# A change to a kernel

A Trainium2 kernel in raw Bass. Each change is traced through the code before it is run; then its result is given, and at the end why.

## The inputs

From the reference program:

~~~python
D_MODEL = 1024
BATCH = 1
SEQ = 1024
DEPTH = 1
HEAD_DIM = 64
FOX_HEADS = 8
DIL_GROUPS = ((128, 1), (512, 4), (2048, 16))
DIL_HEADS_PER_GROUP = 4
DIL_HEADS = DIL_HEADS_PER_GROUP * len(DIL_GROUPS)
D_FF = 4 * D_MODEL
ROPE_THETA = 500000.0
ROPE_DIM = HEAD_DIM // 4
Q_BLOCK = 128
EPS = 1e-6
NEG_INF = -1e30
FOX_W = FOX_HEADS * HEAD_DIM
DIL_W = DIL_HEADS * HEAD_DIM
DIL_OUT_W = DIL_HEADS_PER_GROUP * HEAD_DIM
IN_SPLIT_SIZES = (FOX_W, FOX_W, FOX_W, FOX_HEADS, DIL_W, DIL_W, DIL_W, D_MODEL, D_MODEL)
D_IN = sum(IN_SPLIT_SIZES)
kernel_name = 'hybrid_fox_dilated_gated_block'
_drawn_inputs = setup_inputs
def setup_inputs(seed: int = 0) -> dict:
    key = jax.random.key(seed)
    ks = jax.random.split(key, 12)
    f32 = jnp.float32
    def nrm(k, shape, fan_in):
        return jax.random.normal(k, shape, f32) * (fan_in ** -0.5)
    return {
        'x': jax.random.normal(ks[0], (BATCH, SEQ, D_MODEL), f32),
        'norm_attn_g': 1.0 + 0.02 * jax.random.normal(ks[1], (DEPTH, D_MODEL), f32),
        'w_in': nrm(ks[2], (DEPTH, D_MODEL, D_IN), D_MODEL),
        'b_forget': 2.0 + 0.5 * jax.random.normal(ks[3], (DEPTH, FOX_HEADS), f32),
        'w_branch_a': nrm(ks[4], (DEPTH, FOX_W, D_MODEL), FOX_W),
        'w_branch_b': nrm(ks[5], (DEPTH, DIL_OUT_W, D_MODEL), DIL_OUT_W),
        'w_out': nrm(ks[6], (DEPTH, D_MODEL, D_MODEL), D_MODEL),
        'norm_mlp_g': 1.0 + 0.02 * jax.random.normal(ks[7], (DEPTH, D_MODEL), f32),
        'w_up': nrm(ks[8], (DEPTH, D_MODEL, D_FF), D_MODEL),
        'w_down': nrm(ks[9], (DEPTH, D_FF, D_MODEL), D_FF),
        'norm_final_g': 1.0 + 0.02 * jax.random.normal(ks[10], (D_MODEL,), f32),
    }
def setup_inputs(seed=0):
    import zlib
    import numpy as np
    out = dict(_drawn_inputs(seed))
    spreads = {}
    factors = {'norm_attn_g': 6.822, 'norm_mlp_g': 8.932, 'norm_final_g': 8.483}
    for name, (base, spread) in spreads.items():
        noise = np.random.default_rng([zlib.crc32(name.encode()), seed]).standard_normal(out[name].shape)
        drawn = base * np.exp(spread * noise) if base else spread * noise
        out[name] = __import__('jax').numpy.asarray(drawn.astype(out[name].dtype))
    for name, factor in factors.items():
        out[name] = (out[name] * factor).astype(out[name].dtype)
    return out
~~~

## The kernel

This version passes the check below. Parts that the changes do not touch are left out, as marked.

~~~python
from contextlib import ExitStack
import concourse.bass as bass
from concourse import mybir
ALU = mybir.AluOpType
ACT = mybir.ActivationFunctionType
BF16 = mybir.dt.bfloat16
F32 = mybir.dt.float32
F32R = mybir.dt.float32r
AX_X = mybir.AxisListType.X
P = 128
D = 1024
S = 1024
KC = D // P
HD = 64
HALF = 512
# ... lines 16 to 19 left out
DILATIONS = (1, 4, 16)
# ... lines 21 to 30 left out
N_DIL = 2 * len(DILATIONS)
N_FOX = FOX_HEADS // 2
N_GATE = KC
CH0 = 1
CH_OUT = CH0 + 3 * (N_DIL + N_FOX + N_GATE)
# ... lines 36 to 61 left out
A_FORMS = [(0, 0), (0, 1), (0, 2), (1, 0), (1, 1)]
for _n in range(1, UP):
    A_FORMS += [(_n + 1, 0), (_n, 2), (_n + 1, 1)]
A_FORMS += [(UP, 2)] + [(u, b) for u in range(UP + 1, N_FORM) for b in range(3)]
A_FORM = {x: i + 1 for i, x in enumerate(A_FORMS)}
H_FORMS = [(w, k) for k in range(3) for w in ("b11", "b21", "t2")]
H_FORMS += [("b11", 3), ("t13", 0), ("t13", 1), ("t13", 2), ("b21", 3), ("t2", 3), ("t13", 3), ("t4b", 0), ("t4b", 1),
            ("t4b", 2), ("t4b", 3)]
H_FORM = {x: i + 1 for i, x in enumerate(H_FORMS)}
Y_ORDER = (4, 5, 6, 7, 0, 1, 2, 3)
D_ORDER = (P1, P6, P2, P5, P7, P4, P3)
D_FORM = {(c, j): 7 * c + i + 1 for c in range(8) for i, j in enumerate(D_ORDER)}
FINAL = [x for n in range(NB - 4, NB + 1) for x in ((n - 1, "22"), (n - 1, "12"), (n - 1, "21"), (n, "11"))
         if NB - 4 <= x[0] < NB]
def final_events(n):
    return [i for i, (q, what) in enumerate(FINAL) if n == (q if what == "11" else q + 1)]
def dn_forms(n):
    early = {UP + 2: [(1, P6)], UP + 3: [(1, P2), (1, P5)], UP + 4: [(1, P7), (1, P4), (1, P3)]}
    if n in early:
        return early[n]
    c, pos = divmod(n - UP, 4)
    c += 1 if pos else 0
    if c < 2 or c > 7:
        return []
# ... lines 86 to 92 stand in the diff
def group_out(t, s):
    return next((g for g, steps in enumerate(group_steps(t)) if s - 1 in steps[-1:]), None)
ROTATE_OPS = {3: (0,), 4: (1,), 5: (2, 3), 6: (4, 5), 7: (6, 7), 9: (8,), 10: (9,), 11: (10, 11),
              12: (12, 13), 13: (14, 15)}
def dil_of(t):
    return DILATIONS[t // 2] if t < N_DIL else None
def query_tile(s):
    return 2 * (s // 4) + s % 2
def head_of(s):
    return s // 2 % 2
def block_keys(B):
    t, b = divmod(B, BLOCKS)
    keys = [[j for j, _ in key_tiles(t, b // 2 * 2 + e)] for e in range(2)]
    both = [j for j in keys[0] if j in keys[1]]
    order = [(j, (0, 1)) for j in both]
    order += [(j, (e,)) for e in range(2) for j in keys[e] if j not in both]
    return min(keys[0] + keys[1]), order
def key_tiles(t, i):
    dil = dil_of(t)
    if dil is None:
        return [(j, "causal" if j == i else None) for j in range(i + 1)]
    if dil == 16:
        return [(i, None)]
    if i % (8 // dil) == 0:
# ... lines 117 to 147 left out
def build(nc, x, g_attn, w_in, b_forget, w_branch, w_out, g_mlp, w_up, w_down, g_final, rope, f_rows, r_rows, x_mid, hidden, out):
# ... lines 149 to 155 left out
    with ExitStack() as ctx:
# ... lines 157 to 168 left out
        tmp = at("tmp", [P, 7, 1024], F32, 168)
# ... lines 170 to 208 left out
        PS = [ctx.enter_context(nc.psum_tensor(f"ps{i}", [P, 1024], F32)) for i in range(4)]
# ... lines 210 to 229 left out
        k_raw, v_raw = tmp[:, 4, :], tmp[:, 5, :]
        rope_c, rope_s = tmp[:, 0, :], tmp[:, 1, :]
# ... lines 232 to 240 left out
        def score_bias(G, n):
            t, s = divmod(G, STEPS)
# ... lines 243 to 247 left out
        stat_nat = tmp[:, 1, 0:192].rearrange("p (w x c) -> p w x c", w=2, c=4)
        neg_nat, sum_nat = (tmp[:, 1, 96 * w:96 * w + 96].rearrange("p (g c) -> p g c", g=3) for w in range(2))
        mix_e = tmp[:, 1, 192:288].rearrange("p (g c) -> p g c", g=3)
        mix_r = tmp[:, 1, 288:384].rearrange("p (g c) -> p g c", g=3)
        top = tmp[:, 1, 384:416]
        lrow = [tmp[0:8, 0, :], tmp[0:8, 1, :], tmp[0:8, 3, :]]
        inv_wide = tmp[:, 5, :]
        def stat(G, w):
            t, s = divmod(G, STEPS)
# ... lines 257 to 261 left out
        def q_raw(t):
            return tmp[:, 2 + t % 2, :]
        def probs(G):
            if G < STEPS * N_DIL:
                return tmp[:, 6, HALF + (G % 2) * 256:HALF + (G % 2 + 1) * 256]
            return tmp[:, G % 2, :]
        br_in = work[:, :].rearrange("p (s k c) -> p s k c", s=2, k=6)
        og = keep[:, 0:6144].rearrange("p (g c) -> p g c", g=3)
        ob = keep[:, 6144:8192]
        kp = keep[:, :].rearrange("p (k c) -> p k c", k=KC)
        gate0 = (tmp[:, 4, :], tmp[:, 2, :])
# ... lines 273 to 286 left out
        def h_tile(k, e):
            return kp[:, k + 4 * e, :] if (k, e) != (3, 1) else tmp[:, 2, :]
# ... lines 289 to 296 left out
        def a_block(q, what):
            if what in ("a11", "a12"):
                return a_raw_t[q % 2][0][:, ("a11", "a12").index(what), :]
            if what in ("s2", "s1"):
                return a_raw_t[q % 2][1][:, ("s2", "s1").index(what), :]
            return third_raw(q)[:, {"a21": 0, "s3": 0, "a22": 1, "s4": 2}[what], :]
        s1 = [kp[:, 0, left], kp[:, 0, right]]
# ... lines 304 to 311 left out
        def dn_tiles(n):
            pos = (n - UP) % 4
            first = pos // 2 * 4 + pos % 2
            return first, first + 2
        def dn_out(n, what):
            return kp[:, dn_tiles(n)[int(what[0]) - 1], (left, right)[int(what[1]) - 1]]
        def to_natural(g, copy, eng):
            eng.wait_ge(lt_done, g + 1)
            dst, src, dil = lrow[g], PS[g][0:8, :], DILATIONS[g]
            if dil > 1:
                dst = dst.rearrange("p (l r) -> p r l", r=dil)
                src = src.rearrange("p (r l) -> p r l", r=dil)
            copy(dst, src).then_inc(lt_out[g], 1)
# ... lines 325 to 385 left out
        spr_out = sem("spr_out")
        comb_ok = sem("comb_ok")
# ... lines 388 to 454 left out
        def _(sp):
            def load_chunk(slot, src, dst=None):
                dst = raw[slot][:, :] if dst is None else dst
                n = src.shape[1] * src.shape[2]
                sp.dma_start(dst[:, 0:n].rearrange("p (k c) -> p k c", k=src.shape[1]), src).then_inc(w_in_s[slot], 16)
# ... lines 460 to 481 left out
            sp.dma_start(tmp[:, 0:2, :], rope).then_inc(rope_in, 16)
            for c in range(2, CH_OUT):
                t, j = divmod(c - CH0, 3)
                t, j = {2: (MIX + 1, 0), 3: (MIX, 2), 4: (MIX + 1, 1)}.get(c - CH0 - 3 * MIX, (t, j))
# ... lines 486 to 489 left out
                if c == CH0 + 5:
# ... lines 491 to 498 left out
                if c == CH0 + 3 * MIX + 5:
# ... lines 500 to 502 left out
                f, rest = divmod(c - (CH0 + 3 * N_DIL + 9), 3)
                if rest == 0 and 0 <= f < N_FOX - 1:
                    spread_inverses(f)
            def xcol(n):
                m = OUT_ORDER[n]
                sp.dma_start(tmp[:, 2 + n % 2, :].rearrange("p (t c) -> p t c", t=8),
# ... lines 509 to 513 left out
            def load_a(q, what):
# ... lines 515 to 517 left out
                else:
                    c, g = divmod(q - UP, 2)
# ... lines 520 to 655 left out
            for n in range(UP + 3, NB):
                c, pos = divmod(n - UP, 4)
# ... lines 658 to 705 left out
        def _(pe):
# ... lines 707 to 749 left out
            def project(u, g, a, b):
                c = CH0 + 3 * u + g // 2
                cols = slice((g % 2) * HALF, (g % 2 + 1) * HALF)
                if a == 0:
                    after(pe, raw_out, 6 * u + g - (1 if u <= N_DIL and g else 0))
                    pe.wait_ge(w_lo, c + 1)
                for n in range(a, b):
                    k, (wp, mp) = n // 3, ((0, 0), (0, 1), (1, 0))[n % 3]
                    ins = pe.matmul(psp(u, g), wsp[c % 2][:, wp, k * P:(k + 1) * P], hspl[:, mp, k, cols],
                                    start=(n == 0), stop=(n == 23), skip_group_check=True)
                if b == 24:
                    ins.then_inc(w_used if g % 2 else half_done, 1)
            def project_part(G, part):
                t, s = divmod(G, STEPS)
                if t < MIX:
                    for g, steps in enumerate(group_steps(t)):
                        if s in steps:
                            per = 24 // len(steps)
                            a = (s - steps[0]) * per
                            project(t + 1, g, a + per * part // 3, a + per * (part + 1) // 3)
            def scores(G):
                t, s = divmod(G, STEPS)
# ... lines 772 to 775 left out
                if G == STEPS * N_DIL + 1:
                    pe.wait_ge(spr_out, 6)
# ... lines 778 to 811 left out
            def values(B):
                t, b = divmod(B, BLOCKS)
# ... lines 814 to 833 left out
            def mixer_steps(first, last):
                for G in range(first, last + 2):
# ... lines 836 to 839 left out
                    if first <= G - 1 < last:
# ... lines 841 to 845 left out
                    if G % 2 and first <= G - 3 < last:
                        if G % STEPS == 1 and first:
                            inverse_rows(G // STEPS - N_DIL - 1)
                        values((G - 3) // 2)
                    if G % STEPS == 1 and G < last:
                        value_transposes(G // STEPS)
            for g in range(6):
                project(0, g, 0, 24)
            pe.wait_ge(fz_ok, 1)
            mixer_steps(0, STEPS * N_DIL)
            project(N_DIL + 1, 0, 0, 8)
            pe.wait_ge(exp_done, STEPS * N_DIL)
            pe.wait_ge(pt_lo, STEPS * N_DIL)
            pe.wait_ge(on_done, BLOCKS * N_DIL)
            for g in range(3):
                for i in range(8):
                    ins = pe.transpose(PS[g][0:8, i * P:(i + 1) * P],
                                       dil_stat[:, 8 * g + i, :, :].rearrange("p w c -> p (w c)"), ident[:])
                ins.then_inc(lt_done, 1)
            project(N_DIL + 1, 0, 8, 16)
            for g in range(3):
                pe.wait_ge(lt_out[g], 1)
                for i in range(8):
                    ins = pe.transpose(pso[:, g * 64 + i * 8:g * 64 + i * 8 + 8], lrow[g][:, i * P:(i + 1) * P],
# ... lines 870 to 885 stand in the diff
                if n >= 2:
                    pe.wait_ge(spr_out, n - 1)
                for half in range(2):
                    cols = slice(half * HALF, (half + 1) * HALF)
                    ins = pe.matmul(PS[n % 2][:, cols], spread[0:8, pair, :], alpha_st[:, g, cols], start=True, stop=True)
                ins.then_inc(spr_done, 1)
            pe.wait_ge(spr_out, 5)
            mixer_steps(STEPS * N_DIL, STEPS * MIX)
            pe.wait_ge(exp_done, STEPS * MIX)
            pe.wait_ge(pt_lo, units_before(STEPS * MIX))
            pe.wait_ge(on_done, BLOCKS * MIX)
            def branches(c):
                split_products(PS[2], w_of(c), lambda part, k: br_in[:, part, k, :], 4)
                split_products(PS[3], lambda part, k: wsp[c % 2][:, part, (4 + k) * P:(5 + k) * P],
                               lambda part, k: br_in[:, part, 4 + k, :], 2).then_inc(w_used, 1)
            C = CH0 + 3 * MIX
            pe.wait_ge(w_lo, C + 3)
            split_products(PS[0], w_of(C + 2), h_at, KC).then_inc(w_used, 1)
            pe.wait_ge(w_lo, C + 4)
            pe.wait_ge(br_lo, 6)
            pe.wait_ge(raw_out, 6 * MIX + 4)
            branches(C + 3)
            pe.wait_ge(w_lo, C + 5)
            split_products(PS[1], w_of(C + 4), h_at, KC).then_inc(w_used, 1)
# ... lines 910 to 912 left out
            with pe.Fori(1, N_GATE // 2) as it:
                for n in range(6):
                    m, j = divmod(n, 3)
                    c = CH0 + 3 * MIX + n
# ... lines 917 to 924 left out
            def x_chunk(n):
# ... lines 926 to 930 left out
                for t in range(8):
                    ins = pe.transpose(PS[2 + n % 2][:, t * P:(t + 1) * P], tmp[:, 2 + n % 2, t * P:(t + 1) * P],
# ... lines 933 to 959 left out
            def mean_square():
                pe.wait_ge(acc_ok, KC + 1)
                pe.wait_ge(xres, KC)
                for i in range(8):
                    ins = pe.matmul(PS[2][:, i:i + 1], tmp[:, 1, i * P:(i + 1) * P], mean_w[:, 0:1], start=True, stop=True)
# ... lines 965 to 977 left out
            def product(n, j):
# ... lines 979 to 1010 left out
                first = j == P1 or j == P5 and n < UP + 4 or j == P2 and n < 2
                o = bank_b(n) if j == P2 else bank_c(n) if j == P5 else bank_e(n) if j == P3 else bank_a(n)
                ks = 2 if down else 4
                for k in range(ks):
# ... lines 1015 to 1017 left out
                    for m, (wp, mp) in enumerate(((0, 0), (0, 1), (1, 0))):
                        ins = pe.matmul(o, a_part(n, j, wp, k), b_block(n, j, mp, k), start=(first and k == 0 and m == 0),
# ... lines 1020 to 1046 left out
        def _(act):
            act.sem_inc(sig_ok, 1)
            chain = [0]
            def link(ins):
                chain[0] += 1
                ins.then_inc(achain, 1)
                act.wait_ge(achain, chain[0])
            def split_hi(c, wait=0):
                act.wait_ge(w_in_s[c % 2], 16 * (c // 2 + 1))
                after(act, w_used, c - 1)
                act.copy(wsp[c % 2][:, 0, :], raw[c % 2][:, :]).then_inc(w_hi, 1)
# ... lines 1058 to 1075 left out
            split_hi(0)
# ... lines 1077 to 1080 left out
            for c in range(4, KC):
                x_hi(0, c)
            square(6)
            square(7)
            root(1)
            split_hi(1)
            for c in range(KC):
                x_hi(1, c)
            act.wait_ge(consts, N_CONST)
            act.copy(spread[:], spread_f[:]).then_inc(spread_ok, 1)
            split_hi(2)
            act.wait_ge(fz_ok, 1)
            fz, fe = forget[:2]
            link(act.activation(fe, fz, ACT.Abs))
            link(act.activation(fe, fe, ACT.Exp, scale=-1.0))
            act.activation(fe, fe, ACT.Ln, bias=1.0).then_inc(fln_ok, 1)
            def group_wait(u, g):
                if g % 2:
                    act.wait_ge(w_used, CH0 + 3 * u + g // 2 + 1)
                else:
                    act.wait_ge(half_done, 3 * u + g // 2 + 1)
            def raw_evacuate(u, g):
                group_wait(u, g)
                if g == 0:
# ... lines 1105 to 1112 stand in the diff
                    if u < N_DIL:
                        act.wait_ge(roped, 16 * u + 16)
                half = g % 2
                if g < 4:
                    dst = (k_raw if g < 2 else q_raw(u))[:, half * HALF:(half + 1) * HALF]
                    src = psp(u, g)
                else:
                    d = dil_of(u) or 1
                    n = HALF // d
                    dst = v_raw.rearrange("p (r l) -> p r l", r=d)[:, :, half * n:(half + 1) * n]
                    src = psp(u, g).rearrange("p (l r) -> p r l", r=d)
                act.copy(dst, src).then_inc(raw_out, 1)
            def k_stack(u, h):
                act.wait_ge(raw_out, 6 * u + 2)
                if u < N_DIL:
                    act.wait_ge(roped, 16 * u + 8)
                after(act, qk_done, STEPS * (u - 1))
                row = 64 * h
                act.copy(ordered(k_st[u % 2][h][row:row + 64], u), natural(k_raw[row:row + 64], u)).then_inc(k_hi, 1)
            def query_hi(B, n):
                t, b = divmod(B, BLOCKS)
                if n == 0:
                    act.wait_ge(raw_out, 6 * t + 4)
                    if t < N_DIL:
                        act.wait_ge(roped, 16 * t + 16)
                    after(act, qk_done, 2 * B - 2)
                row = 64 * (b % 2)
                dst = row if n == 0 else 64 - row
                act.activation(pair_view(q_st(B)[dst:dst + 64, 0, :], t), pair_tokens(q_raw(t)[row:row + 64], t, b // 2),
                               ACT.Copy, scale=-QSCALE).then_inc(q_hi, 1)
            def values_hi(t):
                for bank in range(2):
                    act.wait_ge(vt_done, 2 * t + bank + 1)
                    after(act, pv_done, BLOCKS * t)
                    act.copy(v_part[0][:, 4 * bank:4 * bank + 4, :, :],
                             PS[2][:, bank * HALF:(bank + 1) * HALF].rearrange("p (t h d) -> p t h d", t=4, h=2)
                             ).then_inc(v_hi, 1)
            def exps(G):
                n = len(tiles_of(G))
                act.wait_ge(max_done, G + 1)
                after(act, tr_done, units_before(G - 1))
                act.activation(probs(G)[:, 0:n * P], psc[G % 2][:, 0:n * P], ACT.Exp,
# ... lines 1155 to 1161 stand in the diff
                    after(act, pv_done, G // 2 - 1)
                    act.copy(pt_tiles(G, 0, a, b),
                             PS[2][:, (u % 2) * HALF:(u % 2) * HALF + (b - a) * P].rearrange("p (j c) -> p j c", c=P)
                             ).then_inc(pt_hi, 1)
            def inverse_rows(f):
                act.wait_ge(pv_done, BLOCKS * (N_DIL + f + 1))
                after(act, inv_stored, 16 * f)
                act.copy(inv_rows[0:STEPS, :], inv_bank).then_inc(inv_out, 1)
            def out_part(B):
                row = 64 * (B % 2)
                act.wait_ge(pv_done, B + 1)
                after(act, on_done, B - 1)
                act.copy(o_part[row:row + 64, :], o_bank(B)[64 - row:P - row, :]).then_inc(op_done, 1)
            def mixer_steps(first, last):
                for G in range(first, last + 3):
                    t, s = divmod(G, STEPS)
                    if group_out(t, s) is not None and G < last:
                        raw_evacuate(t + 1, group_out(t, s))
                    if s == 0 and G > first:
                        raw_evacuate(t, 5 if t < MIX else 3)
                    if G % 2 == 0 and first <= G - 4 < last:
                        if s == 2 and first:
                            inverse_rows(t - N_DIL - 1)
                        out_part((G - 4) // 2)
                    if G < last:
                        exps(G)
                    if first <= G - 1 < last:
                        probs_hi(G - 1)
                    if G < last:
                        for B, n in query_ops(G):
                            query_hi(B, n)
                        if s == 1:
                            values_hi(t)
                        if s == (0 if t == N_DIL else 2):
                            split_hi(CH0 + 3 * t + 4)
                        if t == MIX - 1 and s == 9:
                            split_hi(CH0 + 3 * t + 5)
                        if t + 1 < MIX:
                            if s == 7:
                                split_hi(CH0 + 3 * t + 5)
                            if s in (8, 9):
                                k_stack(t + 1, s - 8)
                            if s == 13:
                                split_hi(CH0 + 3 * t + 6)
            raw_evacuate(0, 0)
            raw_evacuate(0, 1)
            split_hi(3)
            raw_evacuate(0, 2)
            k_stack(0, 0)
            k_stack(0, 1)
            raw_evacuate(0, 3)
            split_hi(4)
            raw_evacuate(0, 4)
            query_hi(0, 0)
            query_hi(0, 1)
            raw_evacuate(0, 5)
# ... lines 1218 to 1232 stand in the diff
            for k in BR_ORDER:
                src = keep[:, k * 1024:(k + 1) * 1024] if k < 4 else ob[:, (k - 4) * 1024:(k - 3) * 1024]
                if k < 4:
                    act.wait_ge(norm_ok, k + 1)
                act.copy(br_in[:, 0, k, :], src).then_inc(br_hi, 1)
            C = CH0 + 3 * MIX
            split_hi(C + 3)
            act.wait_ge(raw_out, 6 * MIX + 4)
            for x in gate0:
                act.activation(x, x, ACT.Sigmoid).then_inc(sig_ok, 1)
            for n, gate in ((2, 0), (3, None), (4, 1), (5, None)):
                act.wait_ge(w_used, C + n + 1)
                if gate is not None:
                    act.activation(tmp[:, gate, :], PS[gate][:], ACT.Sigmoid).then_inc(sig_ok, 1)
                split_hi(C + n + 2)
            def gates(it, last):
                for n in range(6):
                    m, j = divmod(n, 3)
                    c = CH0 + 3 * MIX + n
                    if j < 2:
                        act.wait_ge(w_used, it * 6 + (c + 1))
                        act.wait_ge(mixed_ok, it * 2 + m + PRIME)
                        act.activation(tmp[:, j, :], PS[j][:], ACT.Sigmoid).then_inc(sig_ok, 1)
                    if last and n == 5:
# ... lines 1257 to 1276 left out
            def square_mid(n):
# ... lines 1278 to 1281 left out
                act.activation(tmp[:, 0, :], kp[:, m, :], ACT.Square).then_inc(sq_ok, 1)
# ... lines 1283 to 1313 left out
            def copy_s1(q):
# ... lines 1315 to 1321 left out
                act.copy(s1[q] if q < 2 else bank_b(q), bank_a(q)).then_inc(s1_ok, 1)
# ... lines 1323 to 1355 left out
            for n in range(KC):
# ... lines 1357 to 1365 left out
                if n + 2 < KC:
                    split_hi(CH_OUT + n + 2)
# ... lines 1368 to 1463 left out
        def _(dve):
# ... lines 1465 to 1467 left out
            def link(ins):
                chain[0] += 1
                ins.then_inc(dchain, 1)
                dve.wait_ge(dchain, chain[0])
            def split_lo(c, half=None):
                cols = slice(0, 1024) if half is None else slice(half * HALF, (half + 1) * HALF)
                dve.wait_ge(w_hi, c + 1)
                ins = dve.tensor_tensor(wsp[c % 2][:, 1, cols], raw[c % 2][:, cols],
                                        wsp[c % 2][:, 0, cols].bitcast(F32), ALU.subtract)
                if half != 0:
                    ins.then_inc(w_lo, 1)
            for half in range(2):
                h4 = slice(4 * half, 4 * half + 4)
                dve.wait_ge(x_sq, 4 * half + 4)
                dve.tensor_scalar(xstat[:, h4], xstat[:, h4], 1.0 / D, EPS, ALU.mult, ALU.add).then_inc(x_st, 1)
# ... lines 1483 to 1485 left out
                for i in range(4):
                    t = 4 * half + i
                    dve.tensor_scalar(x_tile(t), x_tile(t), xrstd[:, t:t + 1], None, ALU.mult).then_inc(x_scaled, 1)
                if half == 0:
                    split_lo(0)
                else:
                    split_lo(1)
                for c in range(KC):
# ... lines 1494 to 1497 left out
                    dve.scalar_tensor_tensor(out=hspl[:, 1, c, cols], in0=bank, scalar=ga_g[:, c:c + 1],
                                             in1=hspl[:, 0, c, cols].bitcast(F32), op0=ALU.mult,
# ... lines 1500 to 1505 left out
            dve.tensor_scalar(fz, PS[2][0:H8, :], bfor[0:H8, :], None, ALU.add).then_inc(fz_ok, 1)
            split_lo(2)
            link(dve.memset(fo, 1.0))
            dve.wait_ge(fln_ok, 1)
            dve.wait_ge(fz_ok, 1)
            link(dve.scalar_tensor_tensor(out=fz, in0=fz, scalar=0.0, in1=fe, op0=ALU.min, op1=ALU.subtract))
            dve.tensor_tensor_scan(fc, fo, fz, 0.0, ALU.mult, ALU.add).then_inc(fcum_ok, 1)
            dve.wait_ge(consts, N_CONST)
            def rotate(u, which, half, n):
                cols = slice(half * HALF, (half + 1) * HALF)
                x = (k_raw, q_raw(u))[which][:, cols]
                other = v_raw[:, cols]
                if n == 0:
# ... lines 1519 to 1522 left out
                    ins = dve.stream_shuffle(other, x, swap)
                else:
                    dve.wait_ge(roped, 16 * u + 8 * which + 4 * half + n)
                    if n == 1:
                        ins = dve.tensor_tensor(x, x, rope_c[:, cols], ALU.mult)
                    elif n == 2:
                        ins = dve.tensor_tensor(other, other, rope_s[:, cols], ALU.mult)
                    else:
                        ins = dve.tensor_tensor(x, x, other, ALU.add)
# ... lines 1532 to 1537 left out
            def query_lo(B, n):
                t, b = divmod(B, BLOCKS)
                row = 64 * (b % 2)
                dst = row if n == 0 else 64 - row
                dve.wait_ge(q_hi, 2 * B + n + 1)
                dve.scalar_tensor_tensor(out=pair_view(q_st(B)[dst:dst + 64, 1, :], t),
                                         in0=pair_tokens(q_raw(t)[row:row + 64], t, b // 2), scalar=-QSCALE,
                                         in1=pair_view(q_st(B)[row:row + 64, 0, :].bitcast(F32), t),
                                         op0=ALU.mult, op1=ALU.subtract).then_inc(q_lo, 1)
# ... lines 1547 to 1552 left out
                                      ALU.subtract).then_inc(v_lo, 1)
            def maxes(G):
                n = len(tiles_of(G))
                dve.wait_ge(qk_done, G + 1)
                if G >= STEPS * N_DIL and G % STEPS == 0:
                    f = G // STEPS - N_DIL
                    dve.wait_ge(fbias_in[f % 2], 32 * (f // 2 + 1))
                sc = psc[G % 2][:, 0:n * P]
                dve.tensor_tensor_reduce(sc, sc, score_bias(G, n), 1.0, FMAX, ALU.add, ALU.min,
                                         stat(G, 0)).then_inc(max_done, 1)
            def probs_lo(G):
                for n, (a, b) in enumerate(units_of(G)):
                    u = units_before(G) + n
                    dve.wait_ge(pt_hi, u + 1)
                    dve.tensor_tensor(pt_tiles(G, 1, a, b),
                                      PS[2][:, (u % 2) * HALF:(u % 2) * HALF + (b - a) * P].rearrange("p (j c) -> p j c", c=P),
                                      pt_tiles(G, 0, a, b).bitcast(F32), ALU.subtract).then_inc(pt_lo, 1)
            def inverses(f):
                dve.wait_ge(exp_done, STEPS * (N_DIL + f + 1))
                cols = slice(f * STEPS, (f + 1) * STEPS)
                dve.reciprocal(rowinv[:, cols], fox_stat[:, 1, cols]).then_inc(inv_done, 1)
            def outs(B):
                t, b = divmod(B, BLOCKS)
                row = 64 * (b % 2)
                dst = og[:, t // 2, (t % 2) * 1024:(t % 2 + 1) * 1024] if t < N_DIL else keep[:, (t - N_DIL) * 1024:(t - N_DIL + 1) * 1024]
# ... lines 1578 to 1583 stand in the diff
                o = keep[:, f * 1024:(f + 1) * 1024]
                dve.tensor_tensor(o, o, inv_wide, ALU.mult).then_inc(norm_ok, 1)
            def side_work(G):
                t, s = divmod(G, STEPS)
                u = t + 1
                jobs = []
                if t == MIX - 1 and s == 10:
                    jobs += [lambda: split_lo(CH0 + 3 * t + 5, 0), lambda: split_lo(CH0 + 3 * t + 5, 1)]
                for s0, s1, c in ((1, 1, 3 * t + 4) if t == N_DIL else (3, 4, 3 * t + 4), (8, 8, 3 * t + 5),
                                  (14, 14, 3 * t + 6)):
                    if u < MIX or c == 3 * t + 4:
                        jobs += [lambda c=c: split_lo(CH0 + c, 0)] if s == s0 else []
# ... lines 1596 to 1601 stand in the diff
                    jobs += [lambda n=n: rotate(u, n // 8, n // 4 % 2, n % 4) for n in ROTATE_OPS.get(s, ())]
                return jobs
            def mixer_steps(first, last):
                for G in range(first, last + 3):
                    t, s = divmod(G, STEPS)
                    if G % 2 == 0 and first <= G - 4 < last:
                        outs((G - 4) // 2)
                    jobs = side_work(G) if G < last else []
                    if G < last:
                        maxes(G)
                    for job in jobs[:1]:
                        job()
                    if first <= G - 1 < last:
                        probs_lo(G - 1)
                        if first and G > first and s == 0:
                            inverses(t - N_DIL - 1)
                    if G < last:
                        for B, n in query_ops(G):
                            query_lo(B, n)
                    if s == 1 and G < last:
                        values_lo(t)
                    for job in jobs[1:]:
                        job()
            for n in range(8):
                rotate(0, 0, n // 4, n % 4)
            split_lo(3)
            k_stack(0, 0)
            k_stack(0, 1)
            for n in range(8):
                rotate(0, 1, n // 4, n % 4)
            split_lo(4)
            query_lo(0, 0)
            query_lo(0, 1)
            query_lo(1, 0)
            mixer_steps(0, STEPS * N_DIL)
            for g in (0, 2):
                to_natural(g, lambda dst, src: dve.tensor_copy(dst, src), dve)
            dve.wait_ge(ln_done, 1)
            link(dve.tensor_copy(stat_nat, pso[:, 0:192].rearrange("p (x w c) -> p w x c", w=2, c=4)))
            link(dve.tensor_tensor(top, neg_nat[:, 0, :], neg_nat[:, 1, :], ALU.min))
            link(dve.tensor_tensor(top, top, neg_nat[:, 2, :], ALU.min))
            for g in range(3):
                ins = dve.tensor_tensor(mix_e[:, g, :], top, neg_nat[:, g, :], ALU.subtract)
            ins.then_inc(lsub_ok, 1)
            dve.wait_ge(lexp_ok, 1)
            link(dve.tensor_tensor(mix_r, mix_e, sum_nat, ALU.mult))
            link(dve.tensor_tensor(top, mix_r[:, 0, :], mix_r[:, 1, :], ALU.add))
            link(dve.tensor_tensor(top, top, mix_r[:, 2, :], ALU.add))
            link(dve.reciprocal(top, top))
            for g in range(3):
                ins = dve.tensor_tensor(mix_e[:, g, :], mix_e[:, g, :], top, ALU.mult)
            ins.then_inc(alpha_f, 1)
            dve.wait_ge(alpha_f, 1)
            dve.wait_ge(alpha_hi, 1)
            dve.tensor_tensor(alpha_nat[:, :, :, 1, :], mix_e.rearrange("p g (i h) -> p g i h", i=8),
                              alpha_nat[:, :, :, 0, :].bitcast(F32), ALU.subtract).then_inc(alpha_lo, 1)
            dve.wait_ge(at_done, 3)
            dve.tensor_copy(alpha_st[:, 0, :], PS[0][0:8, :]).then_inc(alpha_row[0], 1)
            dve.wait_ge(on_done, BLOCKS * N_DIL)
# ... lines 1661 to 1676 stand in the diff
                if k == N_FOX - 1:
                    normalise(k)
                dve.wait_ge(br_hi, n + 1)
                dve.tensor_tensor(br_in[:, 1, k, :], src, br_in[:, 0, k, :].bitcast(F32), ALU.subtract).then_inc(br_lo, 1)
            C = CH0 + 3 * MIX
            split_lo(C + 3)
            for n in range(2, 6):
                if n in (3, 5):
                    m = n // 4
                    pair = (gate0, (tmp[:, 0, :], tmp[:, 1, :]))[m]
                    dve.wait_ge(w_used, C + n + 1)
                    dve.wait_ge(sig_ok, 2 * m + 2 + PRIME)
                    for a in range(2):
                        dve.tensor_tensor(pair[a], pair[a], PS[2 + a][:], ALU.mult).then_inc(gmul, 1)
                    dve.wait_ge(gmul, 2 * m + 2 + PRIME)
                    dve.tensor_tensor(kp[:, m, :], pair[0], pair[1], ALU.add).then_inc(mixed_ok, 1)
                split_lo(C + n + 2)
            def mixed_lo(c):
                dve.wait_ge(m_hi, c + 1)
                dve.tensor_tensor(hspl[:, 1, c, :], kp[:, c, :], hspl[:, 0, c, :].bitcast(F32), ALU.subtract).then_inc(m_lo, 1)
            def gates(it, last):
                for n in range(6):
                    m, j = divmod(n, 3)
                    c = CH0 + 3 * MIX + n
# ... lines 1701 to 1703 left out
                    if j == 2:
                        dve.wait_ge(w_used, it * 6 + (c + 1))
                        for a in range(2):
                            dve.wait_ge(sig_ok, it * 4 + (2 * m + a + 1) + PRIME)
                            dve.tensor_tensor(tmp[:, a, :], tmp[:, a, :], PS[2 + a][:], ALU.mult).then_inc(gmul, 1)
                        dve.wait_ge(gmul, it * 4 + (2 * m + 2) + PRIME)
                        a0 = it * 2048 + m * 1024
                        dve.tensor_tensor(keep[:, a0:a0 + 1024] if last else keep[:, bass.ds(a0, 1024)], tmp[:, 0, :], tmp[:, 1, :],
                                          ALU.add).then_inc(mixed_ok, 1)
# ... lines 1713 to 1719 left out
            def add(out, a, b, op=ALU.add):
                return dve.tensor_tensor(out, a, b, op)
            def sums(q, ops=(1, 2, 3, 4)):
                a = {x: a_block(q, x) for x in ("a11", "a12", "a21", "a22", "s1", "s2", "s3", "s4")}
                for i in ops:
                    if i == 1:
# ... lines 1726 to 1730 left out
                        ins = add(a["s1"], a["a21"], a["a22"])
                    elif i == 2:
                        dve.wait_ge(a_sum, 4 * q + 1)
                        ins = add(a["s3"], a["a11"], a["a21"], ALU.subtract)
                    elif i == 3:
                        ins = add(a["s2"], a["s1"], a["a11"], ALU.subtract)
                    else:
# ... lines 1738 to 1746 left out
                        ins = add(a["s4"], a["a12"], a["s2"], ALU.subtract)
# ... lines 1748 to 1754 left out
            def h_t2a(k):
                dve.wait_ge(h_scaled, 2 * k + 2)
                add(up_t2[:, 1, k, :], h_tile(k, 1)[:, right], h_tile(k, 0)[:, right], ALU.subtract).then_inc(h_sum, 1)
            def h_t2b(k):
                dve.wait_ge(h_sum, 5 * k + 1)
                add(up_t2[:, 1, k, :], up_t2[:, 1, k, :], h_tile(k, 0)[:, left]).then_inc(h_sum, 1)
            def h_t4(k):
                dve.wait_ge(hf_lo, H_FORM["b21", k])
                dve.wait_ge(h_sum, 5 * k + 2)
                add(h_tile(k, 1)[:, left], h_tile(k, 1)[:, left], up_t2[:, 1, k, :], ALU.subtract).then_inc(h_sum, 1)
            def h_t1(k):
# ... lines 1766 to 1768 left out
                add(t[:, left], t[:, right], t[:, left], ALU.subtract).then_inc(h_sum, 1)
            def h_t3(k):
                dve.wait_ge(h_sum, 5 * k + 4)
                t = h_tile(k, 0)
                add(t[:, right], h_tile(k, 1)[:, right], t[:, right], ALU.subtract).then_inc(h_sum, 1)
            def h_lo(what, k):
# ... lines 1775 to 1782 left out
                if what in ("t13", "t4b"):
                    e = ("t13", "t4b").index(what)
                    t = up_t4b[:, :, :, k, :].rearrange("p a s c -> p s a c") if e else up_t13[k]
                    ins = add(t[:, 1, :, :], h_tile(k, e).rearrange("p (a c) -> p a c", a=2), t[:, 0, :, :].bitcast(F32),
                              ALU.subtract)
                else:
                    ins = add(out[:, 1, k, :], src, out[:, 0, k, :].bitcast(F32), ALU.subtract)
                ins.then_inc(hf_lo, 1)
            def add_square(n):
                dve.wait_ge(sq_ok, n + 1)
                dve.wait_ge(acc_ok, n + 1)
                add(tmp[:, 1, :], tmp[:, 1, :], tmp[:, 0, :]).then_inc(acc_ok, 1)
            def residual(n):
# ... lines 1796 to 1798 left out
                add(kp[:, m, :], kp[:, m, :], PS[n % 2][:]).then_inc(resid, 1)
            dve.memset(tmp[:, 1, :], 0.0).then_inc(acc_ok, 1)
            for n in range(KC - 1):
# ... lines 1802 to 1816 left out
                if n + 2 < KC:
                    split_lo(CH_OUT + n + 2)
# ... lines 1819 to 1835 left out
            dve.tensor_scalar(xstat[:], PS[2][:, 0:8], EPS, None, ALU.add).then_inc(mean_eps, 1)
# ... lines 1837 to 1841 left out
            def up_r11(q):
# ... lines 1843 to 1850 left out
                if q < 2:
                    src = u11[q]
                    dve.wait_ge(s1_ok, q + 1)
                    add(src, bank_b(q), s1[q]).then_inc(c11_ok, 1)
                    dve.wait_ge(c11_ok, q + 1)
                dve.scalar_tensor_tensor(out=u11[q % 2], in0=src, scalar=0.0, in1=rstd_l,
                                         op0=ALU.max, op1=ALU.mult).then_inc(r11_ok, 1)
            def up_c22(q):
# ... lines 1859 to 1863 left out
                add(u22[q % 2], bank_c(q), s3).then_inc(c22_ok, 1)
            def up_r22(q):
                dve.wait_ge(c22_ok, q + 1)
                dve.scalar_tensor_tensor(out=u22[q % 2], in0=u22[q % 2], scalar=0.0, in1=rstd_r,
                                         op0=ALU.max, op1=ALU.mult).then_inc(r22_ok, 1)
            def up_r21(q):
# ... lines 1870 to 1875 left out
                dve.scalar_tensor_tensor(out=u21, in0=bank_a(q), scalar=0.0, in1=rstd_l,
                                         op0=ALU.max, op1=ALU.mult).then_inc(c21_ok, 1)
            def up_c12(q):
# ... lines 1879 to 1881 left out
                add(u12, bank_c(q), s2[q % 2]).then_inc(c12_ok, 1)
            def up_r12(q):
                dve.wait_ge(c12_ok, q + 1)
                dve.scalar_tensor_tensor(out=u12, in0=u12, scalar=0.0, in1=rstd_r,
                                         op0=ALU.max, op1=ALU.mult).then_inc(r12_ok, 1)
            def t_sums(q, ops=(1, 2, 3, 4)):
                for i in ops:
                    if i == 1:
# ... lines 1890 to 1892 left out
                        ins = add(t3, u22[q % 2], u12, ALU.subtract)
                    elif i == 2:
# ... lines 1895 to 1897 left out
                        ins = add(t2, t3, u11[q % 2])
                    elif i == 3:
                        ins = add(u12, u12, u11[q % 2], ALU.subtract)
                    else:
# ... lines 1902 to 1904 left out
                        ins = add(t4, u21, t2, ALU.subtract)
                    ins.then_inc(t_ok, 1)
            def dn_lo(c, j):
                dve.wait_ge(b_hi, D_FORM[c, j])
                add(dn_b[j][:, c % 2, 1, :, :], dn_raw[j][:, c % 2, 1, :, :], dn_b[j][:, c % 2, 0, :, :].bitcast(F32),
                    ALU.subtract).then_inc(b_lo, 1)
            def dn_add(n, what):
# ... lines 1912 to 1917 left out
                add(o, o, bank(n)).then_inc(signal, 1)
            def dn_last(n, what):
# ... lines 1920 to 1925 left out
                add(o, o, bank_c(n)).then_inc(fin12 if what == "12" else fin22, 1)
            def final_sum(i):
# ... lines 1928 to 1930 left out
                if i == 0:
                    dve.wait_ge(gfin_in, 16)
                    link(dve.memset(f_acc[:], 0.0))
                else:
                    dve.wait_ge(facc, i)
                add(f_acc[:, cols], f_acc[:, cols], f_sq[:, i % 4, :]).then_inc(facc, 1)
# ... lines 1937 to 2032 left out
            for part, tiles in enumerate(((4, 5), (6, 7, 0, 1, 2, 3))):
                cols = (slice(4, 8), slice(0, 4))[part]
                dve.wait_ge(fmean, part + 1)
                dve.tensor_scalar(xstat[:, cols], ps_bank(4 + part)[:, cols], EPS, None, ALU.add).then_inc(fmean_out, 1)
# ... lines 2037 to 2039 left out
                for i in tiles:
                    n = Y_ORDER.index(i)
                    dve.wait_ge(ft_done, n + 1)
                    dve.scalar_tensor_tensor(out=y_tile[i], in0=PS[(1, 3, 0)[n % 3]][:], scalar=xrstd[:, i:i + 1],
                                             in1=f_g[:], op0=ALU.mult, op1=ALU.mult).then_inc(y_ok, 1)
# ... lines 2045 to 2083 left out
~~~

## The check

Each version is built for the chip and then run in the instruction-level simulator with its race detector on. The run must end, and the outputs must be finite and agree with the reference within bounds. A version can fail by a data race, a semaphore race, a deadlock, NaN or inf, wrong values, a read of memory that it has not written, or a refusal by the build. The simulator fills memory that was never written with NaN and refuses most reads of bytes that still belong to an earlier tile. The race detector takes semaphore waits and drains, with what follows from them, as order. Queue order serves between TensorE's matmuls and transposes, except in the row-tile case below; on another engine it does not order a compute instruction's write after an earlier compute instruction's read, whatever the distance. It also counts as data races, when nothing orders them, two engines on one PSUM bank and 32-partition quadrant, reads included; two matmuls from different row tiles of one tiling mode into one bank and quadrant; and two Pool instructions in which different Q7 cores both read or both write the same 16 partitions, the cores being counted from each operand's start partition. A wait on an engine's compute instruction covers its earlier compute instructions. Most reads of SBUF or PSUM bytes last written under another tensor's name are refused, padding included.

## Change 1, to the kernel above

~~~diff
--- before.py
+++ after.py
@@ -86,7 +86,7 @@
     return [(c, j) for j in ((P3,), (P1, P6, P2), (P5,), (P7, P4))[pos]]
 def group_steps(t):
     if t == N_DIL:
-        return (), (), (2, 3, 4, 5), (6, 7, 8, 9), (10, 11, 12), (13, 14, 15)
+        return (), (), (), (0, 1, 2), (4, 5, 6, 7, 8, 9), (10, 11, 12, 13, 14, 15)
     if t == MIX - 1:
         return (0, 1, 2, 3), (4, 5, 6, 7), (8, 9, 10, 11), (12, 13, 14, 15)
     return (0, 1, 2), (3, 4, 5), (6, 7, 8), (9, 10, 11), (12, 13), (14, 15)
@@ -870,16 +870,18 @@
                                        ident[0:8, 0:8])
             ins.then_inc(ln_done, 1)
             project(N_DIL + 1, 0, 16, 24)
+            project(N_DIL + 1, 1, 0, 12)
             pe.wait_ge(alpha_lo, 1)
             for g in range(3):
                 for i in range(8):
                     ins = pe.transpose(PS[g][0:8, i * P:(i + 1) * P],
                                        alpha_nat[:, g, i, :, :].rearrange("p s h -> p (s h)").bitcast(F32), ident[:])
                 ins.then_inc(at_done, 1)
+            project(N_DIL + 1, 1, 12, 24)
             pe.wait_ge(spread_ok, 1)
             for n in range(6):
                 g, pair = divmod(n, 2)
-                project(N_DIL + 1, 1, 4 * n, 4 * n + 4)
+                project(N_DIL + 1, 2, 4 * n, 4 * n + 4)
                 pe.wait_ge(alpha_row[g], 1)
                 if n == 1:
                     pe.wait_ge(alpha_row[1], 1)
@@ -1105,8 +1107,6 @@
                     after(act, k_lo, 2 * u)
                 elif g == 2:
                     after(act, q_lo, 2 * BLOCKS * (u - 1))
-                    if u == N_DIL + 1:
-                        act.wait_ge(comb_ok, 1)
                 elif g == 4:
                     after(act, vt_done, 2 * u)
                     after(act, norm_ok, u - 1 - N_DIL)
@@ -1155,7 +1155,7 @@
                                bias=stat(G, 0), scale=-1.0, accum_out=stat(G, 1)).then_inc(exp_done, 1)
             def probs_hi(G):
                 if G // 2 == BLOCKS * N_DIL + 1:
-                    act.wait_ge(comb_ok, 1)
+                    act.wait_ge(comb_ok, 4)
                 for n, (a, b) in enumerate(units_of(G)):
                     u = units_before(G) + n
                     act.wait_ge(tr_done, u + 1)
@@ -1218,15 +1218,16 @@
             query_hi(1, 0)
             mixer_steps(0, STEPS * N_DIL)
             to_natural(1, lambda dst, src: act.copy(dst, src), act)
-            raw_evacuate(N_DIL + 1, 0)
             act.wait_ge(lsub_ok, 1)
             act.activation(mix_e, mix_e, ACT.Exp).then_inc(lexp_ok, 1)
+            raw_evacuate(N_DIL + 1, 0)
             act.wait_ge(alpha_f, 1)
             act.copy(alpha_nat[:, :, :, 0, :], mix_e.rearrange("p g (i h) -> p g i h", i=8)).then_inc(alpha_hi, 1)
             for g in (1, 2):
                 act.wait_ge(at_done, 3)
                 act.copy(alpha_st[:, g, :], PS[g][0:8, :]).then_inc(alpha_row[g], 1)
             raw_evacuate(N_DIL + 1, 1)
+            raw_evacuate(N_DIL + 1, 2)
             mixer_steps(STEPS * N_DIL, STEPS * MIX)
             act.wait_ge(pv_done, BLOCKS * MIX)
             act.wait_ge(on_done, BLOCKS * MIX)
@@ -1578,6 +1579,14 @@
                 dve.wait_ge(op_done, B + 1)
                 dve.tensor_tensor(pair_tokens(dst[row:row + 64], t, b // 2), pair_view(o_bank(B)[row:row + 64, :], t),
                                   pair_view(o_part[row:row + 64, :], t), ALU.add).then_inc(on_done, 1)
+            def merge(n):
+                g, pair = divmod(n, 2)
+                dst = ob[:, pair * 1024:(pair + 1) * 1024]
+                other = og[:, 0, pair * 1024:(pair + 1) * 1024] if g == 0 else dst
+                dve.wait_ge(spr_out, 6)
+                if g:
+                    dve.wait_ge(comb_ok, pair + 1)
+                dve.tensor_tensor(dst, other, og[:, g + 1, pair * 1024:(pair + 1) * 1024], ALU.add).then_inc(comb_ok, 1)
             def normalise(f):
                 dve.wait_ge(inv_in, 32 * (f + 1))
                 dve.wait_ge(on_done, BLOCKS * (N_DIL + f + 1))
@@ -1596,6 +1605,8 @@
                         jobs += [lambda c=c: split_lo(CH0 + c, 1)] if s == s1 else []
                 if u < MIX and s in (9, 15):
                     jobs.append(lambda: k_stack(u, (s - 9) // 6))
+                if t == N_DIL and s in (0, 1):
+                    jobs += [lambda: merge(2 * s), lambda: merge(2 * s + 1)]
                 if t > N_DIL and s == 11:
                     jobs.append(lambda: normalise(t - N_DIL - 1))
                 if u < N_DIL:
@@ -1661,16 +1672,8 @@
             for n in range(6):
                 g, pair = divmod(n, 2)
                 dve.wait_ge(spr_done, n + 1)
-                dst = ob[:, pair * 1024:(pair + 1) * 1024]
-                one = dst if g == 0 else tmp[:, 3, :]
-                dve.tensor_tensor(one, PS[pair][:], og[:, g, pair * 1024:(pair + 1) * 1024], ALU.mult).then_inc(spr_out, 1)
-                if g > 0:
-                    dve.wait_ge(spr_out, n + 1)
-                    ins = dve.tensor_tensor(dst, dst, one, ALU.add)
-                    if n < 5:
-                        link(ins)
-                    else:
-                        ins.then_inc(comb_ok, 1)
+                own = og[:, g, pair * 1024:(pair + 1) * 1024]
+                dve.tensor_tensor(own, PS[pair][:], own, ALU.mult).then_inc(spr_out, 1)
             mixer_steps(STEPS * N_DIL, STEPS * MIX)
             for n, k in enumerate(BR_ORDER):
                 src = keep[:, k * 1024:(k + 1) * 1024] if k < 4 else ob[:, (k - 4) * 1024:(k - 3) * 1024]
~~~

### Trace

1. Hunks in order.
   - `group_steps(N_DIL)`: group 2 of u=7 loses its mixer steps. Group 3 takes 0–2, group 4 takes 4–9, group 5 takes 10–15.
   - PE, between the mixers: `project(7, 1, ...)` is split 0–12 and 12–24 around the alpha transposes. The six spread trips now carry `project(7, 2, 4n, 4n+4)`.
   - ACT `raw_evacuate`: the `comb_ok` wait before writing `q_raw(7)` is removed.
   - ACT `probs_hi`: the `comb_ok` threshold goes from 1 to 4.
   - ACT main line: `raw_evacuate(7, 0)` moves below the Exp, and `raw_evacuate(7, 2)` is added before the second `mixer_steps`.
   - DVE: new `merge(n)`, adding og planes into `ob` and raising `comb_ok`.
   - DVE `side_work`: merges 0–3 are queued at t=6, s=0 and s=1.
   - DVE spread loop: the product goes in place into `og`; `tmp[:, 3, :]` and the adds disappear.

2. Constants. `DILATIONS` has three entries, so N_DIL = 6. FOX_HEADS = 8 gives N_FOX = 4, and `t == MIX - 1` is then t = 9. CH0 = 1. `divmod(G, STEPS)` with `fox_stat` columns and groups up to step 15 gives STEPS = 16, so the first mixer runs G up to 95 (t = 0..5) and the second starts at G = 96 with t = 6.

3. The moved `raw_evacuate(7, 0)`: can PE and ACT block each other there? PE's `project(7, 1, 0, 12)` waits `raw_out` >= 6*7+1 = 43. The count after u = 0..6 is 42, the last one coming from `if s == 0 and G > first` at G = 96. ACT first waits `lsub_ok`, which DVE raises after `ln_done`; PE raises `ln_done` before `project(7, 0, 16, 24)`. ACT then waits `half_done` >= 22, raised by that 16–24 part. So 43 is reached, and PE goes on to `alpha_lo`. DVE needs `lexp_ok`, which now comes before the evacuation, and ACT raises `alpha_hi` after it. That chain closes.

4. `project(7, 1, 12, 24)` follows the three `at_done` increments. It raises `w_used`. ACT passes `at_done` >= 3, copies alpha rows 1 and 2, and `raw_evacuate(7, 1)` waits `w_used` >= 1+21+0+1 = 23, which that project supplies. `raw_out` becomes 44. The alpha copies on ACT depend on nothing later than `at_done`, so this also closes.

5. The new `project(7, 2, 0, 4)` at n = 0. Here a = 0, so two waits run: `after(pe, raw_out, 6 * u + g - ...)` asks for 44 (u = 7 is above N_DIL, so nothing is subtracted), met in step 4. Then `pe.wait_ge(w_lo, c + 1)` with `c = CH0 + 3 * u + g // 2` = 1 + 21 + 1 = 23 asks for `w_lo` >= 24. Is chunk 23 split by then?

6. Count `w_lo`. It rises in `split_lo` once per chunk. The printed DVE prologue splits 0, 1, 2, 3, 4, giving 5. In the first mixer, `side_work` at each t gives `CH0 + 3t + 4`, `+5` and `+6`:
   - t = 0: chunks 5, 6, 7.
   - t = 3: chunks 14, 15, 16.
   - t = 5: chunks 20, 21, 22.

   The total is 23 when the first mixer ends. The tail trips G = 96..98 add none, because `jobs = side_work(G) if G < last else []`.

7. Where is chunk 23 split? 23 = CH0 + 3t + 4 needs t = 6. On DVE that is `(1, 1, 3 * t + 4) if t == N_DIL`, at G = 97 of the second mixer. `split_lo(23)` itself waits `w_hi` >= 24. On ACT it is `if s == (0 if t == N_DIL else 2): split_hi(CH0 + 3 * t + 4)`, at G = 96, under `if G < last`; with last = 96 in the first mixer this is false, so it belongs to the second call. The straight ACT code between the two mixers holds `to_natural`, Exp, evacuations and alpha copies, with no `split_hi`. The DVE code there has no `split_lo` in what is printed. The diff moves neither split.

   The earlier version did not need it sooner: group 2 of u = 7 began at step 2 of t = 6, after the splits at steps 0 and 1. Group 1, which the spread loop carried, uses chunk 22, already split.

8. Can ACT reach its second mixer anyway? The added `raw_evacuate(N_DIL + 1, 2)` stands in front of it. `group_wait(7, 2)` waits `half_done` >= 3*7 + 1 + 1 = 23. `half_done` counts even groups: 21 for u = 0..6, 22 from (7, 0), and 23 only when `project(7, 2, 20, 24)` finishes at n = 5. So ACT waits on PE.

9. Can DVE? Its loop waits `spr_done` >= 1 at n = 0. PE raises `spr_done` after the project call and the spread matmuls of that trip, so DVE waits on PE too. The cycle is: PE wants `w_lo` 24, DVE's `split_lo(23)` wants DVE past the spread loop and `w_hi` 24, `w_hi` 24 wants ACT past `half_done` 23, and both want PE. The value cannot come from the load side: SP's DMAs raise `w_in_s`, not `w_lo`.

10. Correction check on the count: might an extra `w_lo` come from the half form? `if half != 0` raises it only for half 1 or None, so two half jobs give one increment. At t < 9 each chunk has one half-0 and one half-1 job; at s0 = 3, s1 = 4 they fall on different steps. The total of 23 stands, and it agrees with `w_hi` from ACT: 0–4, then 5–22.

11. Remaining places. Group 3 at steps 0–2 of t = 6 also uses chunk 23, while ACT splits it at s = 0 and DVE at s = 1. PE could wait there, but that is not reached.

12. `merge`: for g = 0 it adds og planes 0 and 1 into `ob` after `spr_out` 6; for g = 1 it adds plane 2 after `comb_ok` >= pair + 1. Merges 0–3 raise `comb_ok` to 4, matching `probs_hi`. All operands are SBUF, legal for VectorE. The in-place product reads PS and `own` and writes `own` over the same pattern; one PSUM input is allowed by the Trainium skill's PSUM page.

13. Dropping the `comb_ok` wait before `q_raw(7)` = `tmp[:, 3, :]`: the old reader `one` is gone. `lrow[2]`, in the same plane, is read by PE transposes ahead of `project(7, 2)`, whose `half_done` covers them. No overlap remains.

14. Weighing. The merge arithmetic and the moved evacuation close. The new early use of chunk 23 does not: its split lies behind two engines that wait on the very product that needs it, on every schedule. No race is certain before that point. The forecast is a deadlock at PE's `w_lo` >= 24.

Verdict before the run: it deadlocks (chance of passing: 3 in 100).

### Result

The version deadlocked.

~~~text
DeadlockException: Deadlock detected!
simulate(): machine quiescent with 31 timeline(s) still parked — deadlock:
  core 0 I-11262: parked on SemWait { wait: SyncWait { sync_type: semaphore, id: 138, ant_name: Some("half_done"), wait_mode: sem_ge_imm, wait_value: Some(23), wait_reg: None }, receive_overhead_ns: 4 }
  core 0 I-14454: parked on SemWait { wait: SyncWait { sync_type: semaphore, id: 174, ant_name: Some("spr_done"), wait_mode: sem_ge_imm, wait_value: Some(1), wait_reg: None }, receive_overhead_ns: 7 }
  core 0 I-16992: parked on SemWait { wait: SyncWait { sync_type: semaphore, id: 96, ant_name: Some("barrier_Pool_Activation_PE_DVE_SP_gather"), wait_mode: sem_ge_imm, wait_value: Some(4), wait_reg: None }, receive_overhead_ns: 8 }
  core 0 I-186: parked on SemWait { wait: SyncWait { sync_type: semaphore, id: 116, ant_name: Some("w_lo"), wait_mode: sem_ge_imm, wait_value: Some(24), wait_reg: None }, receive_overhead_ns: 0 }
  core 0 I-3624: parked on SemWait { wait: SyncWait { sync_type: semaphore, id: 116, ant_name: Some("w_lo"), wait_mode: sem_ge_imm, wait_value: Some(24), wait_reg: None }, receive_overhead_ns: 29 }
[cut]
~~~

## Trying a fix

Steps 5 to 9 found it: `w_lo` 24, `half_done` 23 and `spr_done` 1 in the message. Chunk 23 must be split between the mixers. The same slip hides at chunk 24: group 4 starts at step 4, its splits stand at 7 and 8. They take chunk 23's old steps.

~~~diff
--- before.py
+++ after.py
@@ -1194,9 +1194,9 @@
                             values_hi(t)
                         if s == (0 if t == N_DIL else 2):
-                            split_hi(CH0 + 3 * t + 4)
+                            split_hi(CH0 + 3 * t + (5 if t == N_DIL else 4))
                         if t == MIX - 1 and s == 9:
                             split_hi(CH0 + 3 * t + 5)
                         if t + 1 < MIX:
-                            if s == 7:
+                            if s == 7 and t != N_DIL:
                                 split_hi(CH0 + 3 * t + 5)
                             if s in (8, 9):
@@ -1227,4 +1227,5 @@
                 act.wait_ge(at_done, 3)
                 act.copy(alpha_st[:, g, :], PS[g][0:8, :]).then_inc(alpha_row[g], 1)
+            split_hi(CH0 + 3 * N_DIL + 4)
             raw_evacuate(N_DIL + 1, 1)
             raw_evacuate(N_DIL + 1, 2)
@@ -1599,6 +1600,7 @@
                 if t == MIX - 1 and s == 10:
                     jobs += [lambda: split_lo(CH0 + 3 * t + 5, 0), lambda: split_lo(CH0 + 3 * t + 5, 1)]
-                for s0, s1, c in ((1, 1, 3 * t + 4) if t == N_DIL else (3, 4, 3 * t + 4), (8, 8, 3 * t + 5),
-                                  (14, 14, 3 * t + 6)):
+                mid = 1 if t == N_DIL else 8
+                for s0, s1, c in ((3, 4, 3 * t + 4), (mid, mid, 3 * t + 5),
+                                  (14, 14, 3 * t + 6))[int(t == N_DIL):]:
                     if u < MIX or c == 3 * t + 4:
                         jobs += [lambda c=c: split_lo(CH0 + c, 0)] if s == s0 else []
@@ -1670,4 +1672,5 @@
             dve.tensor_copy(alpha_st[:, 0, :], PS[0][0:8, :]).then_inc(alpha_row[0], 1)
             dve.wait_ge(on_done, BLOCKS * N_DIL)
+            split_lo(CH0 + 3 * N_DIL + 4)
             for n in range(6):
                 g, pair = divmod(n, 2)
~~~

`split_hi(23)` needs `w_used` 22 and `split_lo(23)` needs `w_hi` 24, both reachable before the spread loop, so `w_lo` reaches 24. Chunk 24 needs `w_used` 23, given by `project(7, 1, 12, 24)`, and is split before group 4. Each chunk is still split once and in order. The risk is in left-out lines: the load's waits, overlays of `wsp[1]`, and data races that the deadlock hid. Passing is more likely than not. Chance of passing: 82 in 100.

The patched version passed the check.

The run confirms that the deadlock is gone; the patched version was not run on a chip. The patch cures the fault and keeps the change; chunk 23's split no longer stands in the second mixer. "must be split between the mixers" is too strong: any place serves that ACT reaches before `raw_evacuate(N_DIL + 1, 2)` and DVE before its spread loop, if the splits' own waits, `w_used` 22 and `w_hi` 24, can be met there. The chunk 24 blockage rests on left-out lines. The `w_used` thresholds follow from printed arguments, but the helper `after` and the first increments of `w_used` are left out. No run tested the chunk 24 hunks alone.

## Why change 1 failed

The deciding rule is in the code: a wait is never met when its only producer stands behind waits for work that the waiter does only after it. Before the change, group 2 of u = 7 began at step 2 of t = 6, after both splits of its chunk, and the spread loop carried only a product whose chunk was already split. The same semaphore cycle would hang a chip.

The trace in hindsight. The forecast was right. Steps 5 to 9 decided it, and they hold. The message shows the waited values; the chunk and the reached count of 23 come from the code. Step 11 stops short: group 4 starts at step 4 and uses chunk 24, whose splits stay at s = 7 on ACT and s = 8 on DVE in the failing version. That is likely a second blockage, which no run showed; the deciding order in PE's mixer is left out. The patched version moves those splits to s = 0 and s = 1. The failing run does not test the merge and `q_raw` checks of steps 12 and 13; the patched version keeps those lines and passed.

To carry over. When a product is moved earlier across a phase boundary, recompute which weight chunk its first trip waits for, and check that every engine preparing that chunk reaches the split without waiting on that product.
